# A change to a kernel

A Trainium2 kernel in raw Bass for eight cores. Each change is traced through the code before it is run; then its result is given, and at the end why.

## The inputs

From the reference program:

~~~python
D_MODEL = 1024
BATCH = 4
SEQ = 8192
DEPTH = 2
A_WIDTH = D_MODEL // 2
CONV_WIDTH = 3
B_WIDTH = D_MODEL // 2
POOL_WINDOWS = (2, 4, 8, 16)
B_GROUPS = len(POOL_WINDOWS)
B_GROUP_DIM = B_WIDTH // B_GROUPS
EVEN_IN = 4 * A_WIDTH + 2 * B_WIDTH
EVEN_MIX = A_WIDTH + B_WIDTH
C_WIDTH = D_MODEL
C_HEADS = 8
C_HEAD_DIM = C_WIDTH // C_HEADS
CHUNK = 128
ODD_IN = 3 * C_WIDTH
N_EVEN = (DEPTH + 1) // 2
N_ODD = DEPTH // 2
EPS = 1e-6
def setup_inputs(seed: int = 0) -> dict:
    key = jax.random.key(seed)
    ks = jax.random.split(key, 16)
    f32 = jnp.float32
    nrm = lambda k, shape, s: jax.random.normal(k, shape, f32) * s
    return {
        "x": nrm(ks[0], (BATCH, SEQ, D_MODEL), 1.0),
        "pre_norm": 1.0 + nrm(ks[1], (DEPTH, D_MODEL), 0.05),
        "post_norm": 1.0 + nrm(ks[2], (DEPTH, D_MODEL), 0.05),
        "even_w_in": nrm(ks[3], (N_EVEN, D_MODEL, EVEN_IN), D_MODEL ** -0.5),
        "even_conv_w": nrm(ks[4], (N_EVEN, CONV_WIDTH, A_WIDTH), CONV_WIDTH ** -0.5),
        "even_pool_w": nrm(ks[5], (N_EVEN, B_GROUPS, B_GROUP_DIM, B_GROUP_DIM), B_GROUP_DIM ** -0.5),
        "even_pool_scale": 1.0 + nrm(ks[6], (N_EVEN, B_WIDTH), 0.1),
        "even_w_out": nrm(ks[7], (N_EVEN, EVEN_MIX, D_MODEL), EVEN_MIX ** -0.5),
        "odd_w_in": nrm(ks[8], (N_ODD, D_MODEL, ODD_IN), D_MODEL ** -0.5),
        "odd_ln_g": 1.0 + nrm(ks[9], (N_ODD, C_WIDTH), 0.05),
        "odd_ln_b": nrm(ks[10], (N_ODD, C_WIDTH), 0.02),
        "odd_w_s": nrm(ks[11], (N_ODD, C_HEADS, CHUNK, CHUNK), CHUNK ** -0.5),
        "odd_b_s": 1.0 + nrm(ks[12], (N_ODD, C_HEADS, CHUNK), 0.1),
        "odd_w_out": nrm(ks[13], (N_ODD, C_WIDTH, D_MODEL), C_WIDTH ** -0.5),
    }
~~~

## The kernel

This version passes the check below. Parts that the changes do not touch are left out, as marked.

~~~python
import numpy as np
import concourse.bass as bass
import concourse.mybir as mybir
from concourse.bass_utils import run_bass_kernel_spmd
from contextlib import ExitStack
F32 = mybir.dt.float32
BF16 = mybir.dt.bfloat16
AF = mybir.ActivationFunctionType
ALU = mybir.AluOpType
NCORES = 8
D = 1024
T = 512
NT = 8
NB = 2 * NT
HAL = 16
EPS = 1e-6
RD = 1.0 / 32
NA = 112
NA2 = 256
RING = 6
NPE = 2
def layer_of(k):
    return 0 if k < NT else 1
def _order():
    st = [("ldp", 0, 0), ("ldp", 0, 1), ("ldp", 0, 2), ("ldp", 0, 3), ("ldp", -1, 0),
# ... lines 26 to 30 left out
    for k in range(NB):
        p, n = k - 1, k + 1
        last = n == NB
        def nxt(*kinds):
            return [] if last else [(kind, n, i) for kind, i in kinds]
        def prv(*kinds):
            return [] if p < 0 else [(kind, p, i) for kind, i in kinds]
        head = []
        if k >= 2:
            head += [("st", k - 2, 3)]
        head += nxt(("ldp", 2), ("ldp", 3))
        mid1 = prv(("st", 0), ("ldr", 2))
        mid2 = prv(("st", 1), ("ldr", 3))
        mid2 += [("ldr", k, 0), ("ldr", k, 1)]
        if k + 2 < NB:
            mid2 += [("ldp", k + 2, 0), ("ldp", k + 2, 1)]
        mid3 = prv(("st", 2))
        if k == 1:
            head = [("ldr", 0, 0), ("ldr", 0, 1), ("ldp", 2, 0), ("ldp", 2, 1), ("ldp", 2, 2), ("ldp", 2, 3)]
        def out(u):
            return prv(("out", u), ("pvar", u))
        if k == 0:
# ... lines 53 to 58 left out
            st += [("A", 0, 3), ("sq", 1, 2), ("var", 1, 2), ("A", -1, 3), ("tr", 1, 0), ("tr", 1, 1), ("B", -1, 2)]
            st += [("sq", 1, 3), ("var", 1, 3), ("pre", 1, 2), ("fold", 0, 3), ("pre", 1, 3), ("conv", 0, 3), ("B", 0, 2), ("tr", 1, 2)]
            st += [("tr", 1, 3), ("late", 0, 2), ("B", -1, 3), ("B", 0, 3)]
        elif k == 1:
            st += head
            st += [("A", k, 0), ("B", k, 0), ("out", p, 0), ("pvar", p, 0), ("conv", k, 0), ("pst", p, 0)] + mid1
            st += [("A", k, 1)] + nxt(("sq", 0), ("sq", 1)) + [("conv", k, 1), ("out", p, 1), ("pvar", p, 1)]
            st += [("pst", p, 1)] + mid2 + [("B", k, 1)] + nxt(("ssum", 0), ("var", 0), ("sq", 2))
            st += [("A", k, 2)] + nxt(("sq", 3), ("pre", 0), ("pre", 1)) + [("out", p, 2), ("pvar", p, 2), ("conv", k, 2)]
            st += [("pst", p, 2)] + mid3 + nxt(("tr", 0)) + [("B", k, 2)] + nxt(("ssum", 1), ("var", 1), ("tr", 1))
            st += [("A", k, 3)] + nxt(("pre", 2), ("pre", 3), ("tr", 2), ("tr", 3), ("gm", 0))
            st += [("out", p, 3), ("pvar", p, 3), ("conv", k, 3), ("pst", p, 3), ("B", k, 3)]
        elif layer_of(k) == 0:
            st += head
            st += [("A", k, 0)] + nxt(("sq", 0), ("sq", 1))
            st += [("B", k, 0)] + prv(("out", 0)) + nxt(("ssum", 0), ("var", 0)) + prv(("pvar", 0)) + [("conv", k, 0)]
            st += prv(("pst", 0)) + mid1
            st += [("A", k, 1)] + nxt(("pre", 0), ("pre", 1)) + [("conv", k, 1)]
            st += prv(("out", 1), ("pvar", 1)) + nxt(("sq", 2)) + prv(("pst", 1)) + mid2
            if k == 2:
                st += [("mask", 2, 0)]
            if k == NT - 1:
                st += [("wuz", k, h) for h in range(3)]
            st += [("B", k, 1)] + nxt(("sq", 3), ("tr", 0))
            st += [("A", k, 2)] + nxt(("ssum", 1), ("var", 1), ("tr", 1))
            st += prv(("out", 2), ("pvar", 2)) + [("conv", k, 2)] + [("setup1", 2, 0), ("setup2", 2, 0)] * (k == 2)
            st += prv(("pst", 2)) + mid3 + nxt(("pre", 2), ("pre", 3)) + [("B", k, 2)]
            if k == NT - 1:
                st += [("wuz", k, h) for h in range(3, 6)]
            st += [("A", k, 3)] + nxt(("tr", 2), ("tr", 3), ("gm", 0))
            st += prv(("out", 3), ("pvar", 3)) + [("conv", k, 3)] + prv(("pst", 3)) + [("B", k, 3)]
            if k == 2:
                st += [("wv", 2, 0)]
            if k == NT - 1:
                st += [("wuz", k, 6), ("wuz", k, 7)]
        elif k == NT:
            st += head
            st += [("V", k, 0), ("vn", k, 0), ("V", k, 1), ("vn", k, 1), ("V", k, 2), ("vn", k, 2)]
            st += [("out", p, 0), ("pvar", p, 0), ("pst", p, 0)] + mid1
            st += [("V", k, 3), ("vn", k, 3)] + nxt(("sq", 0)) + [("H", k, 0), ("out", p, 1), ("pvar", p, 1)] + nxt(("sq", 1))
            st += [("S", k, 0), ("yh", k, 0), ("pst", p, 1)] + mid2 + [("wout1", k, 0)]
            st += [("S", k, 1), ("H", k, 1), ("yh", k, 1), ("wout1", k, 1)] + nxt(("sq", 2))
            st += [("S", k, 2), ("H", k, 2), ("yh", k, 2), ("wout1", k, 2)] + nxt(("ssum", 0), ("var", 0), ("sq", 3))
            st += [("out", p, 2), ("pvar", p, 2)] + nxt(("pre", 0), ("pre", 1)) + [("pst", p, 2)] + mid3 + [("wout1", k, 3)]
            st += [("S", k, 3), ("H", k, 3), ("yh", k, 3)] + nxt(("tr", 0), ("ssum", 1), ("var", 1))
            st += [("S", k, 4), ("H", k, 4), ("yh", k, 4)] + nxt(("tr", 1), ("pre", 2), ("pre", 3))
            st += [("S", k, 5), ("H", k, 5), ("yh", k, 5)] + nxt(("tr", 2))
            st += [("out", p, 3), ("pvar", p, 3)] + nxt(("tr", 3), ("gm", 0)) + [("pst", p, 3)]
            st += [("S", k, 6), ("H", k, 6), ("yh", k, 6)]
            st += [("S", k, 7), ("H", k, 7), ("yh", k, 7)]
        else:
            st += head
            st += [("V", k, 0), ("vn", k, 0)] + nxt(("sq", 0))
            st += [("V", k, 1), ("vn", k, 1)] + nxt(("sq", 1))
            st += [("out", p, 0), ("pvar", p, 0), ("pst", p, 0)] + mid1 + [("V", k, 2), ("vn", k, 2)]
            st += [("V", k, 3), ("vn", k, 3)] + nxt(("ssum", 0), ("var", 0)) + [("out", p, 1), ("pvar", p, 1)]
            st += [("H", k, 0), ("pst", p, 1)] + mid2 + [("S", k, 0), ("yh", k, 0)] + nxt(("pre", 0))
            st += [("S", k, 1), ("H", k, 1), ("yh", k, 1)] + nxt(("pre", 1))
            st += [("S", k, 2), ("H", k, 2), ("yh", k, 2)] + nxt(("tr", 0), ("sq", 2))
            st += [("out", p, 2), ("pvar", p, 2)] + nxt(("tr", 1), ("sq", 3)) + [("pst", p, 2)] + mid3
            st += [("ldr", k, 2), ("ldr", k, 3)] * last
            st += [("S", k, 3), ("H", k, 3), ("yh", k, 3)] + nxt(("ssum", 1), ("var", 1))
            st += [("S", k, 4), ("H", k, 4), ("yh", k, 4)] + nxt(("pre", 2))
            st += [("S", k, 5), ("H", k, 5), ("yh", k, 5)] + nxt(("pre", 3), ("tr", 2))
            st += ([("out", p, 3), ("pvar", p, 3)] + nxt(("tr", 3), ("gm", 0)) + [("pst", p, 3)]) * (not last)
            st += [("S", k, 6), ("H", k, 6), ("yh", k, 6)]
            st += [("S", k, 7), ("H", k, 7), ("yh", k, 7)]
    k = NB - 1
# ... lines 127 to 130 left out
ORDER = _order()
def _numbered(kinds):
    return {s: n + 1 for n, s in enumerate(s for s in ORDER if s[0] in kinds)}
def build_nc():
    TOK = NT * T
# ... lines 136 to 145 left out
    win0_d = dt("win0", [20, 128, 8, 128], F32, kind="ExternalInput").ap()
    wxp_d = dt("wxp", [4, 128, D], F32, kind="ExternalInput").ap()
    winv_d = dt("winv", [D, D], F32, kind="ExternalInput").ap()
    winz_d = dt("winz", [16, 128, 8, 128], F32, kind="ExternalInput").ap()
    wout_d = [dt(f"wout{l}", [D, D], F32, kind="ExternalInput").ap() for l in range(2)]
    x1_d = dt("x1", [TOK, D], F32, kind="Internal").ap()
    out_d = dt("out", [TOK, D], F32, kind="ExternalOutput").ap()
    es = ExitStack()
    with es:
        def sb(name, shape, dtype):
            return es.enter_context(nc.sbuf_tensor(name, shape, dtype))
        def ps(name, shape, dtype):
            return es.enter_context(nc.psum_tensor(name, shape, dtype))
        def sem(name):
            return es.enter_context(nc.semaphore(name))
# ... lines 161 to 178 left out
        edge = sb("edge", [128, 4 * HAL], F32)
        vbuf = sb("vbuf", [128, 4, D], BF16)
        tmpo = [sb(f"tmpo{i}", [128, D], F32) for i in range(2)]
        gpo = sb("gpo_sb", [128, 2, D], F32)
        cst = sb("cstA", [128, NA], F32)
        cst2 = sb("cst2_sb", [128, NA2], F32)
        onesf = sb("onesf", [128, 128], F32)
        cterm = sb("cterm", [128, 8, 128], F32)
        wsT = sb("wsT_bf", [128, 8, 128], BF16)
        plw = sb("plw_bf", [128, 4, 128], BF16)
        identb = sb("identb", [128, 128], BF16)
        small = sb("small", [128, 354], F32)
        psG = [ps(f"psG{i}", [128, 2 * 512], F32) for i in range(3)]
        psO = ps("psO", [128, D], F32)
        s_cst, s_blk, s_wst, s_bsb, s_plw = [
            sem(n) for n in ("cst_in", "blk_in", "wst_in", "bsb_in", "plw_in")]
        s_gpo = [sem(f"gpo{l}_in") for l in range(2)]
        s_ld = [sem(f"ring_in{i}") for i in range(RING)]
        s_st = [sem(f"stored{i}") for i in range(RING)]
        s_w0 = [sem(f"w0_{i}_in") for i in range(12)]
        s_wo0 = [sem(f"wout0_{q}_in") for q in range(4)]
        s_wo1 = sem("wout1_in")
        s_wv = sem("wv_in")
        s_wxp = [sem(f"wxp{j}_in") for j in range(4)]
        s_wz = [sem(f"wz{h}_in") for h in range(8)]
        g_eps, s_half, s_warm, s_ones, s_zero, s_rcnt, s_ident, s_masked, s_rows, s_cterm = [
            sem(n) for n in ("pool_eps", "half_done", "warm_done", "ones_done", "zeroed", "rcnt_done", "ident_done", "masked", "rowsums", "cterm_done")]
        p_tr, p_ch, p_ss, p_fold, p_v, p_sv, p_out = [
            sem(n) for n in ("pe_tr", "pe_chunk", "pe_ss", "pe_fold", "pe_v", "pe_sv", "pe_out")]
        a_table, a_sq, a_xs, a_fold, a_xa, a_za, a_xp, a_zp, a_vn, a_zh, a_po = [
            sem(n) for n in ("act_table", "act_sq", "act_xs", "act_fold", "act_xa", "act_za", "act_xp", "act_zp", "act_vn", "act_zh", "act_po")]
        d_var, d_xs, d_hT, d_halo, d_h, d_g, d_c1, d_c2, d_xh, d_sum, d_pool, d_edge, d_yb, d_bn, d_agg, \
            d_lnv, d_nm, d_sv, d_uz, d_pv, d_to, d_pg, d_tr, d_gm = [
                sem(n) for n in ("dve_var", "dve_xs", "dve_hT", "dve_halo", "dve_h", "dve_g", "dve_c1", "dve_c2",
                                 "dve_xh", "dve_sum", "dve_pool", "dve_edge", "dve_yb", "dve_bn", "dve_agg",
# ... lines 214 to 217 left out
        cwc = lambda j, i: cst[:, 16 + j * 3 + i:17 + j * 3 + i]
        pscl = lambda j: cst[:, 28 + j:29 + j]
        lngc = lambda h: cst[:, 32 + h:33 + h]
        lnbc = lambda h: cst[:, 40 + h:41 + h]
        neghalf = lambda n: small[:, 346:346 + n]
        rcnt = lambda g: small[:, 282 + g * 16:298 + g * 16]
        maskv = cst2[:, 0:128]
        blk = cst2[:, 128:256]
        wxp = Wv[:, 4:8, :]
        wm = Wv[:, 0:2, :].rearrange("p k n -> p (k n)").bitcast(F32)
        par = lambda k: max(k, 0) % 2
        col = lambda k, a, b: small[:, par(k) * 140 + a:par(k) * 140 + b]
        c_ss = lambda k, a, b: col(k, a, b)
        c_var = lambda k, a, b: col(k, 16 + a, 16 + b)
# ... lines 232 to 236 left out
        nSq, nVar, nPre, nTr, nA, nB, nV, nH, nS, nOut, nSt = [
            _numbered((kind,)) for kind in ("sq", "var", "pre", "tr", "A", "B", "V", "H", "S", "out", "st")]
        realA = {s: n + 1 for n, s in enumerate(s for s in ORDER if s[0] == "A" and s[1] >= 0)}
        realB = {s: n + 1 for n, s in enumerate(s for s in ORDER if s[0] == "B" and s[1] >= 0)}
        nXs = nSq
        nSum1 = {s: n + 1 for n, s in enumerate(s for s in ORDER if s[0] == "var" and s[1] >= NPE)}
        vcols = lambda k, j: (0, 1) if k < 0 else (j, j + 1) if k < NPE else (8 * j, 8 * j + 8)
        var_of = lambda k, u: ("var", k, u if k < NPE else u // 2)
        nHT = {s: n + (n >= nTr["tr", 0, 3]) for s, n in nTr.items()}
        parts = {"A": ("xa", "gc", "za", "gb"), "B": ("xp", "zp"), "fold": ("f0", "f1"), "V": ("v0", "v1"), "H": ("z", "u"),
                 "S": ("s",), "tr": ("t",), "ssum": ("q",), "setup1": ("r0", "r1")}
        units, nCh = [], {}
        for s in ORDER:
            for part in () if s[0] == "tr" and s[1] >= NPE else (("ha",) if s[0] == "A" and s[1] < 0 else ("xp",) if s[0] == "B" and s[1] < 0
                         else parts.get(s[0], ())):
                units.append((s, part))
                if s[0] in ("A", "B", "H"):
# ... lines 254 to 256 left out
        def bank(s, part):
            n = number[s, part] % 6
            return psG[n // 2][:, (n % 2) * 512:(n % 2 + 1) * 512]
# ... lines 260 to 271 left out
        def pso(k, u):
            return psO[:, :] if k < NB - 1 or u == 3 else psG[u][:, :]
        @block.sync
        def _(e):
            def ring_free(s):
                n = use[s] - RING
                if n < 0:
                    return
                kind, k, u = uses[n]
                if kind == "ldp":
                    e.wait_ge(a_xs, nPre["pre", k, u])
                    if k < 1:
                        e.wait_ge(d_xs, nPre["pre", k, u])
                else:
                    e.wait_ge(*stored["st", k, u])
            for s in ORDER:
                kind, k, u = s
                if kind in ("ldp", "ldr"):
# ... lines 290 to 308 left out
                    if s == ("ldp", 1, 3):
                        e.dma_start(out=cst2[:, :], in_=cst2_d[:, :]).then_inc(s_blk, 16)
                        e.wait_ge(s_wo0[1], 16)
                        e.dma_start(out=gpo[:, 0, :], in_=gpo_d[:, 0:D]).then_inc(s_gpo[0], 16)
                    if s == ("ldp", 3, 3):
                        e.dma_start(out=gpo[:, 1, :], in_=gpo_d[:, D:2 * D]).then_inc(s_gpo[1], 16)
                    if s == ("ldp", 2, 3):
                        e.dma_start(out=wm, in_=wst_d[:, :]).then_inc(s_wst, 16)
                        e.dma_start(out=cterm[:, :, :], in_=bsb_d.rearrange("p (h t) -> p h t", h=8)).then_inc(s_bsb, 16)
                elif kind == "st":
                    ti = k % NT
                    dst = (x1_d if layer_of(k) == 0 else out_d)[ti * T + u * 128:ti * T + u * 128 + 128, :]
                    if k < NB - 1:
                        e.wait_ge(g_add, nOut["out", k, u])
                    elif u == 3:
                        for eh in range(2):
# ... lines 325 to 334 left out
        def _(e):
            def bank_free(s, part):
                n = number[s, part] - 6
                if n >= 0:
                    released(*units[n])
            def released(q, part):
# ... lines 341 to 362 left out
                elif part == "u":
                    e.wait_ge(d_uz, nH[q])
                elif part == "s":
                    e.wait_ge(d_sv, nS[q])
                elif part == "t":
                    e.wait_ge(d_hT, nHT[q])
                elif part == "q":
                    e.wait_ge(d_var, nSum1["var", q[1], q[2]])
                elif part == "r0":
                    e.wait_ge(s_cterm, 4)
                elif part == "r1":
                    e.wait_ge(s_cterm, 8)
            def chunk(slot, dst, rhs, ready=None):
                for dk in range(8):
                    if ready is not None:
                        rows_ready(ready, dk)
                    i = e.matmul(out=dst, lhsT=Win[:, slot, dk, :], rhs=rhs[:, dk, :], start=(dk == 0), stop=(dk == 7))
                return i
            def first_half(pair):
                e.wait_ge(d_hT, nHT["tr", 0, 1])
                e.wait_ge(s_w0[pair], 16)
                for i in (2 * pair, 2 * pair + 1):
                    part = parts["A"][i]
                    bank_free(("A", 0, 0), part)
                    chunk(i, bank(("A", 0, 0), part)[:, 0:256], hT[0][:, :, 0:256])
            def rows_ready(k, dk):
                if k >= NPE:
                    e.wait_ge(d_gm, 8 * (k - NPE) + dk + 1)
                elif dk == 0:
                    e.wait_ge(d_hT, nHT["tr", k, 3] - (k == 0))
                elif dk == 4 and k == 0:
                    e.wait_ge(d_hT, nHT["tr", 0, 3])
            def warm(n):
                for _ in range(n):
                    e.matmul(out=psO[:, 0:512], lhsT=vbuf[:, 0, 0:128], rhs=vbuf[:, 0, 0:512], start=True, stop=True)
            e.wait_ge(s_warm, 1)
            for s in ORDER:
                kind, k, j = s
                if kind == "tr" and k < NPE:
# ... lines 402 to 409 left out
                    dst = bank(s, "t").bitcast(BF16)
                    e.wait_ge(a_xs, nPre["pre", k, j])
                    if k < 1:
                        e.wait_ge(d_xs, nPre["pre", k, j])
                    bank_free(s, "t")
                    for dk in range(8):
                        i = e.transpose(out=dst[:, dk * 128:dk * 128 + rows], in_=xi[0:rows, dk * 128:(dk + 1) * 128],
                                        identity=identb[0:rows, 0:rows])
                    i.then_inc(p_tr, 1)
                    if k == 0 and j == 3:
                        warm(4)
                        first_half(1)
                elif kind in ("A", "B") and k < 0:
                    e.wait_ge(d_hT, nHT["tr", -1, 0])
                    if kind == "A":
                        bank_free(s, "ha")
                        e.wait_ge(s_w0[3 * j], 16)
                        chunk(6 * j, bank(s, "ha")[:, 0:HAL], hTh)
                        chunk(6 * j + 1, bank(s, "ha")[:, HAL:2 * HAL], hTh).then_inc(p_ch, 1)
                    else:
                        bank_free(s, "xp")
                        e.wait_ge(a_fold, 2 * j + 2)
                        chunk(6 * j + 4, bank(s, "xp")[:, 0:HAL], hTh).then_inc(p_ch, 1)
                elif kind in ("A", "B"):
                    if s == ("A", 0, 0):
                        for i, part in enumerate(parts["A"]):
                            chunk(i, bank(s, part)[:, 256:512], hT[0][:, :, 256:512],
                                  0 if i == 0 else None).then_inc(p_ch, 1)
                        continue
                    for i, part in enumerate(parts[kind]):
                        if k == 0 and i % 2 == 0:
                            e.wait_ge(s_w0[3 * j + (2 if kind == "B" else i // 2)], 16)
                        bank_free(s, part)
                        chunk(6 * j + (4 if kind == "B" else 0) + i, bank(s, part), hT[par(k)],
                              k if s == ("A", k, 0) and i == 0 else None).then_inc(p_ch, 1)
                elif kind == "ssum":
                    if k == NPE and j == 0:
                        e.wait_ge(s_blk, 16)
                    e.wait_ge(a_sq, nSq["sq", k, 2 * j + 1])
                    bank_free(s, "q")
                    e.matmul(out=bank(s, "q")[:, 0:8], lhsT=blk, rhs=c_ss(k, 8 * j, 8 * j + 8), start=True,
                             stop=True).then_inc(p_ss, 1)
                elif kind == "fold":
                    e.wait_ge(s_plw, 16)
                    e.wait_ge(s_wxp[j], 16)
                    for dk in range(8):
                        part = f"f{dk // 4}"
                        if dk % 4 == 0:
# ... lines 458 to 460 left out
                        if dk % 4 == 3:
                            i.then_inc(p_fold, 1)
                elif kind == "V":
                    if nV[s] == 1:
                        e.wait_ge(s_wv, 64)
                    for eh in range(2):
                        part = f"v{eh}"
                        bank_free(s, part)
                        for dk in range(8):
                            if j == 0 and eh == 0:
                                rows_ready(k, dk)
                            i = e.matmul(out=bank(s, part), lhsT=hT[par(k)][:, dk, j * 128:(j + 1) * 128],
                                         rhs=Wv[:, dk, eh * 512:(eh + 1) * 512], start=(dk == 0), stop=(dk == 7))
                        i.then_inc(p_v, 1)
                elif kind == "H":
                    if k == NT:
                        e.wait_ge(s_wz[j], 16)
                    for i, part in enumerate(("z", "u")):
                        bank_free(s, part)
                        chunk(2 * j + i, bank(s, part), hT[par(k)]).then_inc(p_ch, 1)
                elif kind == "S":
                    bank_free(s, "s")
                    e.wait_ge(a_vn, 2 * nV["V", k, 3])
                    for tt in range(4):
                        i = e.matmul(out=bank(s, "s")[:, tt * 128:(tt + 1) * 128],
                                     lhsT=vbuf[:, tt, j * 128:(j + 1) * 128], rhs=wsT[:, j, :], start=True, stop=True)
                    i.then_inc(p_sv, 1)
                elif kind == "setup1":
                    e.wait_ge(s_ones, 1)
                    e.wait_ge(s_masked, 1)
                    for half in range(2):
                        bank_free(s, f"r{half}")
                        e.matmul(out=bank(s, f"r{half}"), lhsT=onesf[:, :], rhs=wm[:, half * 512:(half + 1) * 512],
                                 start=True, stop=True).then_inc(s_rows, 1)
                elif kind == "out":
                    l = layer_of(k)
# ... lines 497 to 499 left out
                    elif nOut[s] > 1:
                        e.wait_ge(d_to, nOut["out", NB - 2, 3] if k == NB - 1 else nOut[s] - 1)
                    if l == 0:
                        e.wait_ge(g_ya, realA["A", k, 3])
# ... lines 504 to 519 left out
        def _(e):
            e.wait_ge(s_zero, 1)
            e.activation(out=small[:, 281:282], in_=small[:, 280:281], func=AF.Square).then_inc(a_table, 1)
            for s in ORDER:
# ... lines 524 to 580 left out
                elif kind == "B":
                    e.wait_ge(p_ch, nCh[s, "xp"])
                    if k > 0:
                        e.wait_ge(d_xh, realB["B", k - 1, j])
                    e.activation(out=xpbuf[j][:, HAL:HAL + T], in_=bank(s, "xp"), func=AF.Copy).then_inc(a_xp, 1)
                    e.wait_ge(p_ch, nCh[s, "zp"])
                    if realB[s] > 2:
                        e.wait_ge(d_yb, realB[s] - 2)
                    e.activation(out=tmpz[realB[s] % 2][:, :], in_=bank(s, "zp"), func=AF.Silu).then_inc(a_zp, 1)
                elif kind == "vn":
                    e.wait_ge(d_nm, nV["V", k, j])
                    if k > NT:
                        e.wait_ge(p_sv, nS["S", k - 1, 7])
                    for eh in range(2):
                        e.activation(out=vbuf[:, j, eh * 512:(eh + 1) * 512], in_=bank(("V", k, j), f"v{eh}"),
                                     func=AF.Identity, bias=c_ln(k, j, 16, 17),
                                     scale=c_ln(k, j, 15, 16)).then_inc(a_vn, 1)
                elif kind == "H":
                    e.wait_ge(p_ch, nCh[s, "z"])
                    if nH[s] > 2:
                        e.wait_ge(g_yh, nH[s] - 2)
# ... lines 602 to 604 left out
                elif kind == "out":
                    e.wait_ge(p_out, nOut[s])
                    if k == NB - 1 and j == 3:
                        for eh in range(2):
                            e.wait_ge(p_out, nOut[s] + eh)
                            e.activation(out=vbuf[:, j, eh * 512:(eh + 1) * 512],
                                         in_=pso(k, j)[:, eh * 512:(eh + 1) * 512], func=AF.Square,
# ... lines 612 to 622 left out
        def _(e):
            nSum = 0
            for s in ORDER:
                kind, k, j = s
                l = layer_of(k)
                if s == ("B", 0, 2):
                    continue
                if kind == "late":
                    kind, s = "B", ("B", k, j)
                if kind == "var" and k >= NPE:
                    lo, hi = vcols(k, j)
                    e.wait_ge(p_ss, 2 * (k - NPE) + j + 1)
                    e.tensor_scalar(out=c_var(k, lo, hi), in0=bank(("ssum", k, j), "q")[:, 0:8], scalar1=EPS,
                                    scalar2=None, op0=ALU.add).then_inc(d_var, 1)
                elif kind == "pre" and k < 1:
                    rows = HAL if k < 0 else 128
                    xi = xs[(nXs["sq", k, j] - 1) % 4]
                    e.wait_ge(g_r, nVar[var_of(k, j)])
                    e.tensor_scalar(out=xi.rearrange("p (c a i) -> p a c i", c=8, a=4)[0:rows, 2:4],
                                    in0=row("ldp", k, j).rearrange("p (a c i) -> p a c i", a=4, c=8)[0:rows, 2:4],
                                    scalar1=c_r(k, j, j + 1)[0:rows, :], scalar2=None, op0=ALU.mult).then_inc(d_xs, 1)
                    if s == ("pre", 0, 3):
                        e.wait_ge(s_zero, 1)
                        e.reciprocal(out=small[:, 282:346], in_=cst[:, 48:112]).then_inc(s_rcnt, 1)
                elif kind == "tr" and k >= NPE:
                    e.wait_ge(a_xs, nPre["pre", k, j])
                    if k >= 2 and j == 0:
                        e.wait_ge(p_ch, last_chunk[k - 2])
                    e.transpose(out=hT[par(k)][:, :, j * 128:(j + 1) * 128],
                                in_=xs[(nXs["sq", k, j] - 1) % 4].rearrange("p (c t) -> p c t", c=8)).then_inc(d_tr, 1)
                elif kind == "gm":
                    e.wait_ge(d_tr, 4 * (k - NPE + 1))
                    for c in range(8):
                        e.tensor_scalar(out=hT[par(k)][:, c, :], in0=hT[par(k)][:, c, :],
                                        scalar1=cst[:, l * 8 + c:l * 8 + c + 1], scalar2=None,
                                        op0=ALU.mult).then_inc(d_gm, 1)
                elif kind == "tr":
                    rows = HAL if k < 0 else 128
                    dst = hTh[:, :, :] if k < 0 else hT[par(k)][:, :, j * 128:j * 128 + rows]
                    e.wait_ge(p_tr, nTr[s])
                    if s == ("tr", 0, 0):
                        e.wait_ge(s_cst, 16)
# ... lines 665 to 679 left out
                elif kind == "A":
                    b = realA[s] % 2
                    e.wait_ge(a_xa, nA[s])
                    e.wait_ge(p_ch, nCh[s, "gc"])
                    if k > 0:
                        e.wait_ge(g_c0, realA["A", k - 1, j])
# ... lines 686 to 809 left out
                elif kind == "pvar":
                    n = nOut["out", k, j]
                    e.wait_ge(a_po, n)
                    e.tensor_scalar(out=c_pv(k, j), in0=c_pss(k, j), scalar1=EPS, scalar2=None,
                                    op0=ALU.add).then_inc(d_pv, 1)
                elif kind == "pg":
                    n = nOut["out", k, j]
# ... lines 817 to 823 left out
                elif kind == "pst" and k == NB - 1:
# ... lines 825 to 829 left out
                    e.scalar_tensor_tensor(out=x_in[:, :], in0=tmpo[n % 2][:, :], scalar=c_pr(k, j), in1=x_in[:, :],
                                           op0=ALU.mult, op1=ALU.add).then_inc(d_to, 1)
                elif kind == "pst":
                    n = nOut["out", k, j]
# ... lines 834 to 839 left out
        def _(e):
            e.memset(ap=small[:, 0:282], constant=0.0).then_inc(s_zero, 1)
            e.memset(ap=neghalf(8), constant=-0.5).then_inc(s_half, 1)
            e.memset(ap=vbuf[:, 0, 0:512], constant=0.0).then_inc(s_warm, 1)
            e.wait_ge(s_warm, 1)
            e.affine_select(out=identb[:, :], in_=vbuf[:, 0, 0:128], pattern=[[-1, 128]], base=0, channel_multiplier=1,
                            compare_op=ALU.not_equal, fill=1.0).then_inc(s_ident, 1)
            e.wait_ge(s_half, 1)
            for s in ORDER:
# ... lines 849 to 858 left out
                elif kind == "plw":
                    e.dma_start(out=plw[:, :, :], in_=plw_d[:, :, :]).then_inc(s_plw, 16)
                    e.memset(ap=onesf[:, :], constant=1.0).then_inc(s_ones, 1)
                elif kind == "var":
                    lo, hi = vcols(k, j)
                    if k < NPE:
                        e.wait_ge(a_sq, nSq["sq", k, hi - 1])
                        e.tensor_scalar(out=c_var(k, lo, hi), in0=c_ss(k, lo, hi), scalar1=EPS, scalar2=0.0,
                                        op0=ALU.add, op1=ALU.add).then_inc(g_eps, 1)
                        e.wait_ge(g_eps, nVar[s])
                    else:
                        e.wait_ge(d_var, nSum1["var", k, j])
                    e.tensor_tensor(out=c_r(k, lo, hi), in0=c_var(k, lo, hi), in1=neghalf(hi - lo),
                                    op=ALU.pow).then_inc(g_r, 1)
                elif kind == "A" and k >= 0:
                    b = realA[s] % 2
                    e.wait_ge(d_h, nA[s] if k > 0 else max(nA[s], nA["A", -1, j]))
                    if realA[s] > 2:
                        e.wait_ge(g_ya, realA[s] - 2)
                    e.tensor_scalar(out=tmpc[b][:, :], in0=hbuf[j][:, 0:T], scalar1=cwc(j, 0), scalar2=0.0,
                                    op0=ALU.mult, op1=ALU.add).then_inc(g_c0, 1)
                elif kind == "conv":
                    n = realA["A", k, j]
                    e.wait_ge(d_c2, n)
                    e.wait_ge(d_g, n)
                    if k >= 2:
                        e.wait_ge(p_out, nOut["out", k - 2, 3])
                    e.tensor_tensor(out=yT[par(k)][:, j, :], in0=tmpc[n % 2][:, :], in1=tmps[n % 2][:, :],
                                    op=ALU.mult).then_inc(g_ya, 1)
# ... lines 888 to 890 left out
                elif kind == "yh":
                    n = nH["H", k, j]
                    e.wait_ge(d_sv, n)
                    e.wait_ge(d_uz, n)
                    e.wait_ge(p_out, nOut["out", k - 2, 3])
                    e.tensor_tensor(out=yT[par(k)][:, j, :], in0=tmpv[n % 2][:, :], in1=tmph[n % 2][:, :],
                                    op=ALU.mult).then_inc(g_yh, 1)
# ... lines 898 to 901 left out
                elif kind == "pst" and k < NB - 1:
# ... lines 903 to 905 left out
                    e.wait_ge(d_to, n)
                    e.tensor_tensor(out=x_in[:, :], in0=x_in[:, :], in1=tmpo[n % 2][:, :], op=ALU.add).then_inc(g_add, 1)
                elif kind == "wout0":
                    e.dma_start(out=Wout0[:, 2 * j:2 * j + 2, :],
                                in_=wout_d[0][j * 256:(j + 1) * 256, :].rearrange(
                                    "(k p) n -> p k n", p=128)).then_inc(s_wo0[j], 16)
                elif kind == "wv":
                    e.wait_ge(s_masked, 2)
                    e.wait_ge(s_rows, 2)
                    e.wait_ge(p_fold, 8)
                    for q in range(4):
                        e.dma_start(out=Wv[:, 2 * q:2 * q + 2, :],
                                    in_=winv_d[q * 256:(q + 1) * 256, :].rearrange(
                                        "(k p) n -> p k n", p=128)).then_inc(s_wv, 16)
                elif kind == "wuz":
                    q = ("A", k, j // 3) if j % 3 < 2 else ("B", k, j // 3)
                    e.wait_ge(p_ch, nCh[q, parts[q[0]][(2 * j + 1) % 6 % 4]])
                    e.dma_start(out=Win[:, 2 * j:2 * j + 2, :, :], in_=winz_d[2 * j:2 * j + 2, :, :, :].rearrange(
                        "s p k n -> p s k n")).then_inc(s_wz[j], 16)
                elif kind == "wout1":
                    e.wait_ge(p_ch, nCh[("B", NT - 1, 3), "zp"])
                    e.dma_start(out=Wout[1][:, 2 * j:2 * j + 2, :],
                                in_=wout_d[1][j * 256:(j + 1) * 256, :].rearrange(
# ... lines 929 to 941 left out
        c[:, 48 + g * 16:48 + (g + 1) * 16] = cnt.astype(np.float32)[None, :]
    return c
def _host_consts2():
    c = np.zeros((128, NA2), np.float32)
    s = np.arange(128)
    c[:, 0:128] = (s[:, None] <= s[None, :]).astype(np.float32)
    c[:, 128:256] = (s[:, None] % 32 == s[None, :] % 32).astype(np.float32)
    return c
def _chunks(w, order):
    c = w.reshape(8, 128, w.shape[1] // 128, 128).transpose(2, 1, 0, 3)
    return np.ascontiguousarray(c[order])
PLACES = np.arange(D).reshape(4, 8, 32).transpose(1, 0, 2).reshape(D)
_NC_CACHE = {}
def kernel(**inputs):
# ... lines 956 to 960 left out
    TOK = NT * T
# ... lines 962 to 972 left out
        lo = c * TOK
# ... lines 974 to 991 left out
~~~

## The check

Each version is built for the chip and then run in the instruction-level simulator with its race detector on. The run must end, and the outputs must be finite and agree with the reference within bounds. A version can fail by a data race, a semaphore race, a deadlock, NaN or inf, wrong values, a read of memory that it has not written, or a refusal by the build. The simulator fills memory that was never written with NaN and refuses most reads of bytes that still belong to an earlier tile. The race detector takes semaphore waits and drains, with what follows from them, as order. Queue order serves between TensorE's matmuls and transposes, except in the row-tile case below; on another engine it does not order a compute instruction's write after an earlier compute instruction's read, whatever the distance. It also counts as data races, when nothing orders them, two engines on one PSUM bank and 32-partition quadrant, reads included; two matmuls from different row tiles of one tiling mode into one bank and quadrant; and two Pool instructions in which different Q7 cores both read or both write the same 16 partitions, the cores being counted from each operand's start partition. A wait on an engine's compute instruction covers its earlier compute instructions. Most reads of SBUF or PSUM bytes last written under another tensor's name are refused, padding included.

## Change 1, to the kernel above

~~~diff
--- before.py
+++ after.py
@@ -16,7 +16,7 @@
 EPS = 1e-6
 RD = 1.0 / 32
 NA = 112
-NA2 = 256
+NA2 = 128
 RING = 6
 NPE = 2
 def layer_of(k):
@@ -42,8 +42,7 @@
         mid1 = prv(("st", 0), ("ldr", 2))
         mid2 = prv(("st", 1), ("ldr", 3))
         mid2 += [("ldr", k, 0), ("ldr", k, 1)]
-        if k + 2 < NB:
-            mid2 += [("ldp", k + 2, 0), ("ldp", k + 2, 1)]
+        more = [("ldp", k + 2, 0), ("ldp", k + 2, 1)] if k + 2 < NB else []
         mid3 = prv(("st", 2))
         if k == 1:
             head = [("ldr", 0, 0), ("ldr", 0, 1), ("ldp", 2, 0), ("ldp", 2, 1), ("ldp", 2, 2), ("ldp", 2, 3)]
@@ -62,16 +61,16 @@
         elif k == 1:
             st += head
             st += [("A", k, 0), ("B", k, 0), ("out", p, 0), ("pvar", p, 0), ("conv", k, 0), ("pst", p, 0)] + mid1
-            st += [("A", k, 1)] + nxt(("sq", 0), ("sq", 1)) + [("conv", k, 1), ("out", p, 1), ("pvar", p, 1)]
-            st += [("pst", p, 1)] + mid2 + [("B", k, 1)] + nxt(("ssum", 0), ("var", 0), ("sq", 2))
-            st += [("A", k, 2)] + nxt(("sq", 3), ("pre", 0), ("pre", 1)) + [("out", p, 2), ("pvar", p, 2), ("conv", k, 2)]
-            st += [("pst", p, 2)] + mid3 + nxt(("tr", 0)) + [("B", k, 2)] + nxt(("ssum", 1), ("var", 1), ("tr", 1))
+            st += [("A", k, 1)] + nxt(("sq", 0), ("sq", 1), ("ss", 0)) + [("conv", k, 1), ("out", p, 1), ("pvar", p, 1)]
+            st += [("pst", p, 1)] + mid2 + [("B", k, 1)] + nxt(("var", 0), ("sq", 2))
+            st += [("A", k, 2)] + nxt(("sq", 3), ("ss", 1)) + more + nxt(("pre", 0), ("pre", 1)) + [("out", p, 2), ("pvar", p, 2), ("conv", k, 2)]
+            st += [("pst", p, 2)] + mid3 + nxt(("tr", 0)) + [("B", k, 2)] + nxt(("var", 1), ("tr", 1))
             st += [("A", k, 3)] + nxt(("pre", 2), ("pre", 3), ("tr", 2), ("tr", 3), ("gm", 0))
             st += [("out", p, 3), ("pvar", p, 3), ("conv", k, 3), ("pst", p, 3), ("B", k, 3)]
         elif layer_of(k) == 0:
             st += head
-            st += [("A", k, 0)] + nxt(("sq", 0), ("sq", 1))
-            st += [("B", k, 0)] + prv(("out", 0)) + nxt(("ssum", 0), ("var", 0)) + prv(("pvar", 0)) + [("conv", k, 0)]
+            st += [("A", k, 0)] + nxt(("sq", 0), ("sq", 1), ("ss", 0))
+            st += [("B", k, 0)] + prv(("out", 0)) + nxt(("var", 0)) + prv(("pvar", 0)) + [("conv", k, 0)]
             st += prv(("pst", 0)) + mid1
             st += [("A", k, 1)] + nxt(("pre", 0), ("pre", 1)) + [("conv", k, 1)]
             st += prv(("out", 1), ("pvar", 1)) + nxt(("sq", 2)) + prv(("pst", 1)) + mid2
@@ -79,8 +78,8 @@
                 st += [("mask", 2, 0)]
             if k == NT - 1:
                 st += [("wuz", k, h) for h in range(3)]
-            st += [("B", k, 1)] + nxt(("sq", 3), ("tr", 0))
-            st += [("A", k, 2)] + nxt(("ssum", 1), ("var", 1), ("tr", 1))
+            st += [("B", k, 1)] + nxt(("sq", 3), ("ss", 1)) + more + nxt(("tr", 0))
+            st += [("A", k, 2)] + nxt(("var", 1), ("tr", 1))
             st += prv(("out", 2), ("pvar", 2)) + [("conv", k, 2)] + [("setup1", 2, 0), ("setup2", 2, 0)] * (k == 2)
             st += prv(("pst", 2)) + mid3 + nxt(("pre", 2), ("pre", 3)) + [("B", k, 2)]
             if k == NT - 1:
@@ -95,12 +94,12 @@
             st += head
             st += [("V", k, 0), ("vn", k, 0), ("V", k, 1), ("vn", k, 1), ("V", k, 2), ("vn", k, 2)]
             st += [("out", p, 0), ("pvar", p, 0), ("pst", p, 0)] + mid1
-            st += [("V", k, 3), ("vn", k, 3)] + nxt(("sq", 0)) + [("H", k, 0), ("out", p, 1), ("pvar", p, 1)] + nxt(("sq", 1))
+            st += [("V", k, 3), ("vn", k, 3)] + nxt(("sq", 0)) + [("H", k, 0), ("out", p, 1), ("pvar", p, 1)] + nxt(("sq", 1), ("ss", 0))
             st += [("S", k, 0), ("yh", k, 0), ("pst", p, 1)] + mid2 + [("wout1", k, 0)]
             st += [("S", k, 1), ("H", k, 1), ("yh", k, 1), ("wout1", k, 1)] + nxt(("sq", 2))
-            st += [("S", k, 2), ("H", k, 2), ("yh", k, 2), ("wout1", k, 2)] + nxt(("ssum", 0), ("var", 0), ("sq", 3))
+            st += [("S", k, 2), ("H", k, 2), ("yh", k, 2), ("wout1", k, 2)] + nxt(("var", 0), ("sq", 3), ("ss", 1)) + more
             st += [("out", p, 2), ("pvar", p, 2)] + nxt(("pre", 0), ("pre", 1)) + [("pst", p, 2)] + mid3 + [("wout1", k, 3)]
-            st += [("S", k, 3), ("H", k, 3), ("yh", k, 3)] + nxt(("tr", 0), ("ssum", 1), ("var", 1))
+            st += [("S", k, 3), ("H", k, 3), ("yh", k, 3)] + nxt(("tr", 0), ("var", 1))
             st += [("S", k, 4), ("H", k, 4), ("yh", k, 4)] + nxt(("tr", 1), ("pre", 2), ("pre", 3))
             st += [("S", k, 5), ("H", k, 5), ("yh", k, 5)] + nxt(("tr", 2))
             st += [("out", p, 3), ("pvar", p, 3)] + nxt(("tr", 3), ("gm", 0)) + [("pst", p, 3)]
@@ -109,15 +108,15 @@
         else:
             st += head
             st += [("V", k, 0), ("vn", k, 0)] + nxt(("sq", 0))
-            st += [("V", k, 1), ("vn", k, 1)] + nxt(("sq", 1))
+            st += [("V", k, 1), ("vn", k, 1)] + nxt(("sq", 1), ("ss", 0))
             st += [("out", p, 0), ("pvar", p, 0), ("pst", p, 0)] + mid1 + [("V", k, 2), ("vn", k, 2)]
-            st += [("V", k, 3), ("vn", k, 3)] + nxt(("ssum", 0), ("var", 0)) + [("out", p, 1), ("pvar", p, 1)]
+            st += [("V", k, 3), ("vn", k, 3)] + nxt(("var", 0)) + [("out", p, 1), ("pvar", p, 1)]
             st += [("H", k, 0), ("pst", p, 1)] + mid2 + [("S", k, 0), ("yh", k, 0)] + nxt(("pre", 0))
-            st += [("S", k, 1), ("H", k, 1), ("yh", k, 1)] + nxt(("pre", 1))
-            st += [("S", k, 2), ("H", k, 2), ("yh", k, 2)] + nxt(("tr", 0), ("sq", 2))
-            st += [("out", p, 2), ("pvar", p, 2)] + nxt(("tr", 1), ("sq", 3)) + [("pst", p, 2)] + mid3
+            st += [("S", k, 1), ("H", k, 1), ("yh", k, 1)] + nxt(("pre", 1), ("sq", 2))
+            st += [("S", k, 2), ("H", k, 2), ("yh", k, 2)] + nxt(("tr", 0), ("sq", 3), ("ss", 1)) + more
+            st += [("out", p, 2), ("pvar", p, 2)] + nxt(("tr", 1)) + [("pst", p, 2)] + mid3
             st += [("ldr", k, 2), ("ldr", k, 3)] * last
-            st += [("S", k, 3), ("H", k, 3), ("yh", k, 3)] + nxt(("ssum", 1), ("var", 1))
+            st += [("S", k, 3), ("H", k, 3), ("yh", k, 3)] + nxt(("var", 1))
             st += [("S", k, 4), ("H", k, 4), ("yh", k, 4)] + nxt(("pre", 2))
             st += [("S", k, 5), ("H", k, 5), ("yh", k, 5)] + nxt(("pre", 3), ("tr", 2))
             st += ([("out", p, 3), ("pvar", p, 3)] + nxt(("tr", 3), ("gm", 0)) + [("pst", p, 3)]) * (not last)
@@ -149,6 +148,7 @@
     winz_d = dt("winz", [16, 128, 8, 128], F32, kind="ExternalInput").ap()
     wout_d = [dt(f"wout{l}", [D, D], F32, kind="ExternalInput").ap() for l in range(2)]
     x1_d = dt("x1", [TOK, D], F32, kind="Internal").ap()
+    ss_d = dt("ss", [2 * (NB - NPE), 128, 8], F32, kind="Internal").ap()
     out_d = dt("out", [TOK, D], F32, kind="ExternalOutput").ap()
     es = ExitStack()
     with es:
@@ -182,6 +182,7 @@
         gpo = sb("gpo_sb", [128, 2, D], F32)
         cst = sb("cstA", [128, NA], F32)
         cst2 = sb("cst2_sb", [128, NA2], F32)
+        gat = sb("gat", [128, 2, 4, 8], F32)
         onesf = sb("onesf", [128, 128], F32)
         cterm = sb("cterm", [128, 8, 128], F32)
         wsT = sb("wsT_bf", [128, 8, 128], BF16)
@@ -192,6 +193,8 @@
         psO = ps("psO", [128, D], F32)
         s_cst, s_blk, s_wst, s_bsb, s_plw = [
             sem(n) for n in ("cst_in", "blk_in", "wst_in", "bsb_in", "plw_in")]
+        s_ss = sem("ss_out")
+        s_gat = [sem(f"gat{i}_in") for i in range(2)]
         s_gpo = [sem(f"gpo{l}_in") for l in range(2)]
         s_ld = [sem(f"ring_in{i}") for i in range(RING)]
         s_st = [sem(f"stored{i}") for i in range(RING)]
@@ -203,8 +206,8 @@
         s_wz = [sem(f"wz{h}_in") for h in range(8)]
         g_eps, s_half, s_warm, s_ones, s_zero, s_rcnt, s_ident, s_masked, s_rows, s_cterm = [
             sem(n) for n in ("pool_eps", "half_done", "warm_done", "ones_done", "zeroed", "rcnt_done", "ident_done", "masked", "rowsums", "cterm_done")]
-        p_tr, p_ch, p_ss, p_fold, p_v, p_sv, p_out = [
-            sem(n) for n in ("pe_tr", "pe_chunk", "pe_ss", "pe_fold", "pe_v", "pe_sv", "pe_out")]
+        p_tr, p_ch, p_fold, p_v, p_sv, p_out = [
+            sem(n) for n in ("pe_tr", "pe_chunk", "pe_fold", "pe_v", "pe_sv", "pe_out")]
         a_table, a_sq, a_xs, a_fold, a_xa, a_za, a_xp, a_zp, a_vn, a_zh, a_po = [
             sem(n) for n in ("act_table", "act_sq", "act_xs", "act_fold", "act_xa", "act_za", "act_xp", "act_zp", "act_vn", "act_zh", "act_po")]
         d_var, d_xs, d_hT, d_halo, d_h, d_g, d_c1, d_c2, d_xh, d_sum, d_pool, d_edge, d_yb, d_bn, d_agg, \
@@ -221,8 +224,7 @@
         lnbc = lambda h: cst[:, 40 + h:41 + h]
         neghalf = lambda n: small[:, 346:346 + n]
         rcnt = lambda g: small[:, 282 + g * 16:298 + g * 16]
-        maskv = cst2[:, 0:128]
-        blk = cst2[:, 128:256]
+        maskv = cst2[:, :]
         wxp = Wv[:, 4:8, :]
         wm = Wv[:, 0:2, :].rearrange("p k n -> p (k n)").bitcast(F32)
         par = lambda k: max(k, 0) % 2
@@ -244,7 +246,7 @@
         var_of = lambda k, u: ("var", k, u if k < NPE else u // 2)
         nHT = {s: n + (n >= nTr["tr", 0, 3]) for s, n in nTr.items()}
         parts = {"A": ("xa", "gc", "za", "gb"), "B": ("xp", "zp"), "fold": ("f0", "f1"), "V": ("v0", "v1"), "H": ("z", "u"),
-                 "S": ("s",), "tr": ("t",), "ssum": ("q",), "setup1": ("r0", "r1")}
+                 "S": ("s",), "tr": ("t",), "setup1": ("r0", "r1")}
         units, nCh = [], {}
         for s in ORDER:
             for part in () if s[0] == "tr" and s[1] >= NPE else (("ha",) if s[0] == "A" and s[1] < 0 else ("xp",) if s[0] == "B" and s[1] < 0
@@ -315,6 +317,16 @@
                     if s == ("ldp", 2, 3):
                         e.dma_start(out=wm, in_=wst_d[:, :]).then_inc(s_wst, 16)
                         e.dma_start(out=cterm[:, :, :], in_=bsb_d.rearrange("p (h t) -> p h t", h=8)).then_inc(s_bsb, 16)
+                elif kind == "ss":
+                    n = 2 * (k - NPE) + u
+                    e.wait_ge(a_sq, nSq["sq", k, 2 * u + 1])
+                    e.dma_start(out=ss_d[n, :, :], in_=c_ss(k, 8 * u, 8 * u + 8)).then_inc(s_ss, 16)
+                    e.wait_ge(s_ss, 16 * (n + 1))
+                    if n > 1:
+                        e.wait_ge(d_var, n - 1)
+                    for b in range(4):
+                        e.dma_start(out=gat[32 * b:32 * b + 32, n % 2, :, :], in_=ss_d[n, :, :].rearrange(
+                            "(a i) c -> i a c", a=4)).then_inc(s_gat[n % 2], 16)
                 elif kind == "st":
                     ti = k % NT
                     dst = (x1_d if layer_of(k) == 0 else out_d)[ti * T + u * 128:ti * T + u * 128 + 128, :]
@@ -366,8 +378,6 @@
                     e.wait_ge(d_sv, nS[q])
                 elif part == "t":
                     e.wait_ge(d_hT, nHT[q])
-                elif part == "q":
-                    e.wait_ge(d_var, nSum1["var", q[1], q[2]])
                 elif part == "r0":
                     e.wait_ge(s_cterm, 4)
                 elif part == "r1":
@@ -442,13 +452,6 @@
                         bank_free(s, part)
                         chunk(6 * j + (4 if kind == "B" else 0) + i, bank(s, part), hT[par(k)],
                               k if s == ("A", k, 0) and i == 0 else None).then_inc(p_ch, 1)
-                elif kind == "ssum":
-                    if k == NPE and j == 0:
-                        e.wait_ge(s_blk, 16)
-                    e.wait_ge(a_sq, nSq["sq", k, 2 * j + 1])
-                    bank_free(s, "q")
-                    e.matmul(out=bank(s, "q")[:, 0:8], lhsT=blk, rhs=c_ss(k, 8 * j, 8 * j + 8), start=True,
-                             stop=True).then_inc(p_ss, 1)
                 elif kind == "fold":
                     e.wait_ge(s_plw, 16)
                     e.wait_ge(s_wxp[j], 16)
@@ -631,9 +634,10 @@
                     kind, s = "B", ("B", k, j)
                 if kind == "var" and k >= NPE:
                     lo, hi = vcols(k, j)
-                    e.wait_ge(p_ss, 2 * (k - NPE) + j + 1)
-                    e.tensor_scalar(out=c_var(k, lo, hi), in0=bank(("ssum", k, j), "q")[:, 0:8], scalar1=EPS,
-                                    scalar2=None, op0=ALU.add).then_inc(d_var, 1)
+                    n = 2 * (k - NPE) + j
+                    e.wait_ge(s_gat[n % 2], 64 * (n // 2 + 1))
+                    e.tensor_reduce(out=c_var(k, lo, hi), in_=gat[:, n % 2, :, :].rearrange("p a c -> p c a"),
+                                    axis=mybir.AxisListType.X, op=ALU.add).then_inc(d_var, 1)
                 elif kind == "pre" and k < 1:
                     rows = HAL if k < 0 else 128
                     xi = xs[(nXs["sq", k, j] - 1) % 4]
@@ -865,9 +869,11 @@
                         e.wait_ge(a_sq, nSq["sq", k, hi - 1])
                         e.tensor_scalar(out=c_var(k, lo, hi), in0=c_ss(k, lo, hi), scalar1=EPS, scalar2=0.0,
                                         op0=ALU.add, op1=ALU.add).then_inc(g_eps, 1)
-                        e.wait_ge(g_eps, nVar[s])
                     else:
                         e.wait_ge(d_var, nSum1["var", k, j])
+                        e.tensor_scalar(out=c_var(k, lo, hi), in0=c_var(k, lo, hi), scalar1=EPS, scalar2=0.0,
+                                        op0=ALU.add, op1=ALU.add).then_inc(g_eps, 1)
+                    e.wait_ge(g_eps, nVar[s])
                     e.tensor_tensor(out=c_r(k, lo, hi), in0=c_var(k, lo, hi), in1=neghalf(hi - lo),
                                     op=ALU.pow).then_inc(g_r, 1)
                 elif kind == "A" and k >= 0:
@@ -945,7 +951,6 @@
     c = np.zeros((128, NA2), np.float32)
     s = np.arange(128)
     c[:, 0:128] = (s[:, None] <= s[None, :]).astype(np.float32)
-    c[:, 128:256] = (s[:, None] % 32 == s[None, :] % 32).astype(np.float32)
     return c
 def _chunks(w, order):
     c = w.reshape(8, 128, w.shape[1] // 128, 128).transpose(2, 1, 0, 3)
~~~

### Trace

1. The hunks, in order.
- `NA2` 256 to 128: `cst2` loses its `blk` half.
- `_order`: `("ldp", k + 2, 0/1)` leaves `mid2` for `more`. `ssum` disappears and `ss` enters behind each odd `sq`. In the odd layer `sq 2` and `sq 3` move up.
- `ss_d` [28,128,8] F32 in DRAM and `gat` [128,2,4,8] F32 in SBUF are added, with semaphores `s_ss` and `s_gat[2]`; `p_ss` goes.
- `maskv` becomes all of `cst2`, and `blk` goes.
- `parts` loses `"ssum": ("q",)`, so PSUM bank numbers shift.
- Sync gains the `ss` branch. PE loses the `q` release and the `ssum` matmul, with its waits on `s_blk` and `a_sq`.
- DVE `var` becomes a `tensor_reduce` of `gat`. Pool `var` adds EPS for every k and waits on `g_eps`.
- `_host_consts2` drops the block matrix.

2. Arithmetic. The old matmul gave row p the sum over rows s with `s % 32 == p % 32`. The new gather `"(a i) c -> i a c", a=4` puts row 32a+i at `gat[32b+i, slot, a, c]` for b = 0..3. The reduce over `"p a c -> p c a"` along X sums the four a for each c. Row 37 (b=1, i=5) gets rows 5, 37, 69 and 101, as before. EPS is then added on Pool. Values match.

3. Legality. Each gather destination has 32 partitions in dim 0 and [4,8] along the row; the source is DRAM, so its permutation is free. `tensor_reduce` reads SBUF F32 [128,8,4] along the free axis and writes [128,8] F32, which the Trainium skill's VectorE page allows. The Pool op is SBUF to SBUF in F32. `gat` adds 256 bytes per partition and `cst2` gives back 512. Semaphores go up by two.

4. DRAM order. Could a gather read `ss_d[n]` before the store lands? The DMA page says one queue does not order two DMAs. `e.wait_ge(s_ss, 16 * (n + 1))` sits between them, and only one store is ever in flight: n=0 waits 16, n=13 waits 224, n=27 waits 448. Each n has its own DRAM slot. Closed by that wait.

5. `gat` slots and `s_gat`. Each n adds 4×16 = 64 to `s_gat[n % 2]`. n=0 waits 64 on slot 0, n=1 waits 64 on slot 1, n=2 waits 128, n=27 waits 64·14 = 896. Only full totals are awaited. Can gather n=2 overwrite slot 0 before reduce 0 has read it, or add to the count early? `e.wait_ge(d_var, n - 1)` asks for 1, the increment of reduce 0. For n=27 it asks 26, the increment of reduce 25. Both questions close on this line.

6. `c_ss` reuse. The DMA of `c_ss(k, 8u, 8u+8)` follows `a_sq` at `nSq["sq", k, 2u+1]`, the wait PE used to make. Can ACT write the same-parity columns of k+2 while the store still reads? The chain is store, `s_ss`, gather, `s_gat`, reduce, `d_var`, Pool, `g_r`. The ACT `pre` lines are left out, yet `pre` scales by `c_r`, so it needs `g_r`; `sq` of k+2 comes later in ACT's order. The chain is longer than the old one and has the same ends.

7. `c_var`. DVE writes it, Pool waits `d_var >= nSum1`, rewrites it in place, and waits `g_eps` before the `pow`. `g_eps` now rises once per `var`. All `var` steps of k < 2 precede those of k = 2, so the r-th gives r = `nVar[s]`. The Pool pair has a completion wait between them. DVE's write for k+2 is behind `s_gat`, the sync wait on `a_sq` of k+2, and ACT's earlier `g_r`. Closed.

8. Deadlock on the sync queue, which now blocks on `a_sq` and `d_var`. The ring has six slots. A steady trip loads, in order, ldp(k+1,2), ldp(k+1,3), ldr(k-1,2), ldr(k-1,3), ldr(k,0), ldr(k,1), ldp(k+2,0), ldp(k+2,1). Six back from ldr(k,0) is ldp(k+1,0), which needs `pre(k+1,0)`, which needs `var(k+1,0)`, which needs `ss(k+1,0)`. Is that `ss` before `mid2`?
- k=1: it follows `A(1,1)`, before `mid2`.
- k=2..7: right after `A(k,0)`.
- k=8: after `sq 1`, before `mid2`.
- k=9..14: after `V 1`.
Six back from ldp(k+2,0) is ldp(k+1,2), needing `pre(k+1,2)` and so `ss(k+1,1)`. Each branch writes `("ss", 1)` directly before `more`. Left in `mid2`, those loads would have blocked the `ss` they need; the move prevents it.

9. Do the engines reach those `pre` steps without a later sync item? At k=1, ldr(1,0) waits `pre(2,0)`, which stands later in the order, behind `sq(2,2)` and `sq(2,3)`. Their rows ldp(2,2), ldp(2,3) are in `head`. `pst(0,1)` on Pool uses ldr(0,1), also in `head`. `var(2,0)` needs only `ss(2,0)`. At k=8, `pre(9,2)` passes `pst(7,2)`, whose ldr(7,2) is in `mid1`; nothing there needs `st(7,2)`, which follows `more`. At k=14 `more` is empty. Load order is unchanged, because `more` stays before the next load in every branch. No cycle appears.

10. The moved `sq`. `sq(n,2)` and `sq(n,3)` use other `xs` entries (number mod 4) than units 0 and 1, and the former users were transposed in the preceding trip. Their rows come from `head`. The ACT lines are left out; the numbering keeps its order.

11. PSUM. Without `q` the unit list is 28 shorter from k = 1 on. `bank` and `bank_free` both work from `number`, so releases follow the new list. The last block's use of whole `psG[u]` has its waits partly left out (lines 497 to 499); no verdict rests on them.

12. The removed `s_blk` wait. `cst2` still arrives with `.then_inc(s_blk, 16)`, and `maskv` is read by `("mask", 2, 0)`, whose lines are left out. Was PE's wait the only one? Formerly PE's wait reached DVE through `p_ss`, so a mask that named only `s_wst` could have leaned on it. No printed line shows such an omission, and no printed line shows a wait on `s_blk` either. This stays open as a possibility, not a finding.

13. Weighing. No printed line yields a failure: values, slot reuse, counts and sync order all close. The riskiest new access is the gather into `gat`, closed by `e.wait_ge(s_ss, 16 * (n + 1))` and `e.wait_ge(d_var, n - 1)`. The remaining doubt is the mask's read of `cst2`. The forecast is a pass.

Verdict before the run: it passes the check (chance of passing: 73 in 100).

### Result

The version passed the check.

## Why change 1 passed

A near version deadlocked:

~~~text
DeadlockException: Deadlock detected!
simulate(): machine quiescent with 5 timeline(s) still parked — deadlock:
  Core 0: SP waits for ACT, ACT waits for PL, PL waits for DVE, DVE waits for SP.
  Core 0: SP is stuck at I-114 (EventSemaphore, just before kernel.py:307): act_xs (Sem170) is 11 and must be >= 12. ACT I-6613 (Activation, kernel.py:552) would add 1, but comes 4 instructions after I-6609, where ACT is stuck; 53 more instructions would add to it.
[cut]
~~~

From that version to this one:

~~~diff
--- before.py
+++ after.py
@@ -43,6 +43,5 @@
         mid2 = prv(("st", 1), ("ldr", 3))
         mid2 += [("ldr", k, 0), ("ldr", k, 1)]
-        if k + 2 < NB:
-            mid2 += [("ldp", k + 2, 0), ("ldp", k + 2, 1)]
+        more = [("ldp", k + 2, 0), ("ldp", k + 2, 1)] if k + 2 < NB else []
         mid3 = prv(("st", 2))
         if k == 1:
@@ -65,5 +64,5 @@
             st += [("A", k, 1)] + nxt(("sq", 0), ("sq", 1), ("ss", 0)) + [("conv", k, 1), ("out", p, 1), ("pvar", p, 1)]
             st += [("pst", p, 1)] + mid2 + [("B", k, 1)] + nxt(("var", 0), ("sq", 2))
-            st += [("A", k, 2)] + nxt(("sq", 3), ("ss", 1), ("pre", 0), ("pre", 1)) + [("out", p, 2), ("pvar", p, 2), ("conv", k, 2)]
+            st += [("A", k, 2)] + nxt(("sq", 3), ("ss", 1)) + more + nxt(("pre", 0), ("pre", 1)) + [("out", p, 2), ("pvar", p, 2), ("conv", k, 2)]
             st += [("pst", p, 2)] + mid3 + nxt(("tr", 0)) + [("B", k, 2)] + nxt(("var", 1), ("tr", 1))
             st += [("A", k, 3)] + nxt(("pre", 2), ("pre", 3), ("tr", 2), ("tr", 3), ("gm", 0))
@@ -80,5 +79,5 @@
             if k == NT - 1:
                 st += [("wuz", k, h) for h in range(3)]
-            st += [("B", k, 1)] + nxt(("sq", 3), ("ss", 1), ("tr", 0))
+            st += [("B", k, 1)] + nxt(("sq", 3), ("ss", 1)) + more + nxt(("tr", 0))
             st += [("A", k, 2)] + nxt(("var", 1), ("tr", 1))
             st += prv(("out", 2), ("pvar", 2)) + [("conv", k, 2)] + [("setup1", 2, 0), ("setup2", 2, 0)] * (k == 2)
@@ -99,5 +98,5 @@
             st += [("S", k, 0), ("yh", k, 0), ("pst", p, 1)] + mid2 + [("wout1", k, 0)]
             st += [("S", k, 1), ("H", k, 1), ("yh", k, 1), ("wout1", k, 1)] + nxt(("sq", 2))
-            st += [("S", k, 2), ("H", k, 2), ("yh", k, 2), ("wout1", k, 2)] + nxt(("var", 0), ("sq", 3), ("ss", 1))
+            st += [("S", k, 2), ("H", k, 2), ("yh", k, 2), ("wout1", k, 2)] + nxt(("var", 0), ("sq", 3), ("ss", 1)) + more
             st += [("out", p, 2), ("pvar", p, 2)] + nxt(("pre", 0), ("pre", 1)) + [("pst", p, 2)] + mid3 + [("wout1", k, 3)]
             st += [("S", k, 3), ("H", k, 3), ("yh", k, 3)] + nxt(("tr", 0), ("var", 1))
@@ -115,5 +114,5 @@
             st += [("H", k, 0), ("pst", p, 1)] + mid2 + [("S", k, 0), ("yh", k, 0)] + nxt(("pre", 0))
             st += [("S", k, 1), ("H", k, 1), ("yh", k, 1)] + nxt(("pre", 1), ("sq", 2))
-            st += [("S", k, 2), ("H", k, 2), ("yh", k, 2)] + nxt(("tr", 0), ("sq", 3), ("ss", 1))
+            st += [("S", k, 2), ("H", k, 2), ("yh", k, 2)] + nxt(("tr", 0), ("sq", 3), ("ss", 1)) + more
             st += [("out", p, 2), ("pvar", p, 2)] + nxt(("tr", 1)) + [("pst", p, 2)] + mid3
             st += [("ldr", k, 2), ("ldr", k, 3)] * last
~~~

The easiest place to break was the sync queue, which runs in order and now also carries `ss`. A ring load whose slot last held an `ldp` waits in `ring_free` on `e.wait_ge(a_xs, nPre["pre", k, u])`. The load six uses after `("ldp", k+1, 2)` is `("ldp", k+2, 0)`, so it waits for `pre(k+1, 2)`. That step needs `var(k+1, 1)`, whose reduce waits on `s_gat`, which only the sync queue's `("ss", k+1, 1)` feeds.

In the near version those loads stood in `mid2`, ahead of `("ss", 1)`. Its message gives the same ring: SP waits for ACT (`act_xs` is 11 and must be >= 12), ACT for Pool, Pool for DVE, DVE for SP. The count fits the trip k = 1: five `pre` of the blocks -1 and 0, four of block 1 and two of block 2 make 11, so the twelfth is `("pre", 2, 2)`, awaited by `("ldp", 3, 0)` at k = 1.

The passing version writes `("ss", 1)` and then `more`, in every branch where `more` is used, so the gather is queued before the load that depends on it. The old kernel could keep the loads in `mid2` because PE's `ssum` supplied the sums without the sync queue. The rule comes from the code's waits and the message.

On a chip. No chip run of this version is shown, and a pass in the simulator leaves that open.

The trace in hindsight. The forecast was right. Step 8 decided it, naming the ring distance, the `pre` to `ss` dependence and the block that the old place would have caused; the near run confirms it.

Step 9 holds. `head` at k = 1 ends with four loads of block 2, then come ldr(0,2), ldr(0,3) and ldr(1,0); six uses back from ldr(1,0) is ldp(2,0), so the wait on `pre(2,0)` is right. That step does stand later in the order, behind `sq(2,2)` and `sq(2,3)`, and this is harmless: the rows of those two are loaded in `head`, and of the `ss` steps `pre(2,0)` needs only `ss(2,0)`, already queued.

Steps 6, 10, 11 and 12 rested partly on left-out lines. The pass settles the doubt about the mask's read of `cst2` for the simulator only.

To carry over. When a step on an in-order DMA queue begins to feed a result that ring-slot releases depend on, follow each later load's slot wait back to that step and check that the step is queued first, in every branch of the schedule.
